# A change to a kernel

A Trainium2 kernel in Tile. Each change is traced through the code before it is run; then its result is given, and at the end why.

## The reference

~~~python
import jax, jax.numpy as jnp
from jax import lax
import numpy as np
D_MODEL = 1024
BATCH = 1
SEQ = 1024
DEPTH = 1
CHUNK = 64
N_LEFT_CHUNKS = 8
HEAD_DIM = 64
N_HEADS_A = 8
N_HEADS_B = 8
WIDTH_A = N_HEADS_A * HEAD_DIM
WIDTH_B = N_HEADS_B * HEAD_DIM
MIX_WIDTH = WIDTH_A + WIDTH_B
MAX_REL = 128
Q_BLOCK = 128
D_FF = 2816
CONV_WIDTH = 3
EPS = 1e-6
NEG_INF = -1e30
kernel_name = "hybrid_chunked_stickbreaking_convffn"
def rmsnorm(x, g):
    xf = x.astype(jnp.float32)
    y = xf * lax.rsqrt(jnp.mean(xf * xf, axis=-1, keepdims=True) + EPS)
    return (y * g.astype(jnp.float32)).astype(x.dtype)
def chunked_attention(q, k, v, bias_table):
    B, S, H, D = q.shape
    nc = S // CHUNK
    band = (N_LEFT_CHUNKS + 1) * CHUNK
    qc = q.reshape(B, nc, CHUNK, H, D)
    def gather_band(t):
        tc = t.reshape(B, nc, CHUNK, H, D)
        tp = jnp.pad(tc, ((0, 0), (N_LEFT_CHUNKS, 0), (0, 0), (0, 0), (0, 0)))
        return jnp.concatenate([tp[:, j:j + nc] for j in range(N_LEFT_CHUNKS + 1)], axis=2)
    kb = gather_band(k)
    vb = gather_band(v)
    scores = jnp.einsum('bnqhd,bnkhd->bnhqk', qc, kb).astype(jnp.float32) * (D ** -0.5)
    qi = jnp.arange(CHUNK)
    kj = jnp.arange(band)
    dist = N_LEFT_CHUNKS * CHUNK + qi[:, None] - kj[None, :]
    rel_idx = jnp.clip(dist, -MAX_REL, MAX_REL) + MAX_REL
    bias = bias_table[:, rel_idx].astype(jnp.float32)
    key_chunk = jnp.arange(nc)[:, None] - N_LEFT_CHUNKS + (kj // CHUNK)[None, :]
    valid = key_chunk >= 0
    scores = jnp.where(valid[None, :, None, None, :], scores + bias[None, None], NEG_INF)
    p = jax.nn.softmax(scores, axis=-1).astype(v.dtype)
    o = jnp.einsum('bnhqk,bnkhd->bnqhd', p, vb)
    return o.reshape(B, S, H * D)
def stick_breaking_attention(q, k, v):
    B, S, H, D = q.shape
    scale = D ** -0.5
    outs = []
    for blk in range(S // Q_BLOCK):
        q0 = blk * Q_BLOCK
        kv_len = q0 + Q_BLOCK
        qb = q[:, q0:kv_len]
        kb = k[:, :kv_len]
        vb = v[:, :kv_len]
        z = jnp.einsum('bqhd,bkhd->bhqk', qb, kb).astype(jnp.float32) * scale
        t_idx = q0 + jnp.arange(Q_BLOCK)[:, None]
        s_idx = jnp.arange(kv_len)[None, :]
        causal = s_idx < t_idx
        log_beta = jax.nn.log_sigmoid(z)
        log_1m = jnp.where(causal, log_beta - z, 0.0)
        suffix = lax.cumsum(log_1m, axis=log_1m.ndim - 1, reverse=True) - log_1m
        a = jnp.where(causal, jnp.exp(log_beta + suffix), 0.0).astype(v.dtype)
        outs.append(jnp.einsum('bhqk,bkhd->bqhd', a, vb))
    o = jnp.concatenate(outs, axis=1)
    return o.reshape(B, S, H * D)
def conv_gated_mlp(h, w_ffn_in, conv_w, conv_b, w_ffn_out):
    u = h @ w_ffn_in
    c = u.shape[-1]
    u = lax.conv_general_dilated(
        u, conv_w[:, None, :], window_strides=(1,), padding=[(CONV_WIDTH - 1, 0)],
        dimension_numbers=('NWC', 'WIO', 'NWC'), feature_group_count=c) + conv_b
    gate, val = jnp.split(u, 2, axis=-1)
    return (jax.nn.silu(gate) * val) @ w_ffn_out
def setup_inputs(seed: int = 0) -> dict:
    key = jax.random.key(seed)
    ks = jax.random.split(key, 16)
    f32 = jnp.float32
    x = jax.random.normal(ks[0], (BATCH, SEQ, D_MODEL), f32)
    norm1_g = 1.0 + 0.02 * jax.random.normal(ks[1], (DEPTH, D_MODEL), f32)
    w_in = jax.random.normal(ks[2], (DEPTH, D_MODEL, 3 * MIX_WIDTH), f32) * D_MODEL ** -0.5
    rel_bias = 0.1 * jax.random.normal(ks[3], (DEPTH, N_HEADS_A, 2 * MAX_REL + 1), f32)
    norm_a_g = 1.0 + 0.02 * jax.random.normal(ks[4], (DEPTH, WIDTH_A), f32)
    norm_b_g = 1.0 + 0.02 * jax.random.normal(ks[5], (DEPTH, WIDTH_B), f32)
    w_out = jax.random.normal(ks[6], (DEPTH, MIX_WIDTH, D_MODEL), f32) * MIX_WIDTH ** -0.5
    norm2_g = 1.0 + 0.02 * jax.random.normal(ks[7], (DEPTH, D_MODEL), f32)
    w_ffn_in = jax.random.normal(ks[8], (DEPTH, D_MODEL, 2 * D_FF), f32) * D_MODEL ** -0.5
    conv_w = jax.random.normal(ks[9], (DEPTH, CONV_WIDTH, 2 * D_FF), f32) * CONV_WIDTH ** -0.5
    conv_b = 0.01 * jax.random.normal(ks[10], (DEPTH, 2 * D_FF), f32)
    w_ffn_out = jax.random.normal(ks[11], (DEPTH, D_FF, D_MODEL), f32) * D_FF ** -0.5
    final_g = 1.0 + 0.02 * jax.random.normal(ks[12], (D_MODEL,), f32)
    return {"x": x, "norm1_g": norm1_g, "w_in": w_in, "rel_bias": rel_bias,
            "norm_a_g": norm_a_g, "norm_b_g": norm_b_g, "w_out": w_out,
            "norm2_g": norm2_g, "w_ffn_in": w_ffn_in, "conv_w": conv_w,
            "conv_b": conv_b, "w_ffn_out": w_ffn_out, "final_g": final_g}
def reference(x, norm1_g, w_in, rel_bias, norm_a_g, norm_b_g, w_out,
              norm2_g, w_ffn_in, conv_w, conv_b, w_ffn_out, final_g):
    B, S, _ = x.shape
    for l in range(DEPTH):
        h = rmsnorm(x, norm1_g[l])
        proj = h @ w_in[l]
        qa, ka, va, qb, kb, vb = jnp.split(
            proj, [WIDTH_A, 2 * WIDTH_A, 3 * WIDTH_A,
                   3 * WIDTH_A + WIDTH_B, 3 * WIDTH_A + 2 * WIDTH_B], axis=-1)
        to_heads = lambda t, nh: t.reshape(B, S, nh, HEAD_DIM)
        ya = chunked_attention(to_heads(qa, N_HEADS_A), to_heads(ka, N_HEADS_A),
                               to_heads(va, N_HEADS_A), rel_bias[l])
        yb = stick_breaking_attention(to_heads(qb, N_HEADS_B), to_heads(kb, N_HEADS_B),
                                      to_heads(vb, N_HEADS_B))
        mixed = jnp.concatenate([rmsnorm(ya, norm_a_g[l]), rmsnorm(yb, norm_b_g[l])], axis=-1)
        x = x + mixed @ w_out[l]
        x = x + conv_gated_mlp(rmsnorm(x, norm2_g[l]), w_ffn_in[l], conv_w[l], conv_b[l], w_ffn_out[l])
    return rmsnorm(x, final_g)
_drawn_inputs = setup_inputs
def setup_inputs(seed=0):
    import zlib
    import numpy as np
    out = dict(_drawn_inputs(seed))
    spreads = {}
    factors = {'norm_a_g': 5.319, 'norm_b_g': 5.129, 'norm2_g': 5.023, 'conv_b': 8.0, 'final_g': 2.887}
    for name, (base, spread) in spreads.items():
        noise = np.random.default_rng([zlib.crc32(name.encode()), seed]).standard_normal(out[name].shape)
        drawn = base * np.exp(spread * noise) if base else spread * noise
        out[name] = __import__('jax').numpy.asarray(drawn.astype(out[name].dtype))
    for name, factor in factors.items():
        out[name] = (out[name] * factor).astype(out[name].dtype)
    return out
~~~

## The kernel

This version passes the check below. Parts that the changes do not touch are left out, as marked.

~~~python
from contextlib import ExitStack, contextmanager
import concourse.bass as bass
import concourse.tile as tile
from concourse import mybir
from concourse._compat import with_exitstack
from concourse.masks import make_identity
F32 = mybir.dt.float32
F32R = mybir.dt.float32r
BF16 = mybir.dt.bfloat16
AF = mybir.ActivationFunctionType
ALU = mybir.AluOpType
AX = mybir.AxisListType
P = 128
T = 1024
D = 1024
KT = 8
G = 2
GW = 512
FF = 2816
NF = FF // P
EPS = 1e-6
NEG = -1e30
EMAX = float(2.0 ** 60)
K_ORDER = (tuple(range(8)), (0, 4, 1, 5, 2, 6, 3, 7))
RING = 7
POOL_I = (0, 3, 6)
T_SLOTS = {
    "t2": ("s0", "s1", "s2", "s3"), "t3": ("s11", "s6", "x0", "x1"), "t4": ("x2", "x4", "x5", "h0"),
}
CHUNKS = (range(5), range(5, 10))
LAST = ((0, 3), (3, 6), (6, 8))
POOLD = (2, 6)
POOLM = (2,)
RATE_B, LEAD_B = 32.0, 8.0
RATES_A, LEAD_A = (27.0, 27.0, 27.5, 28.5), 4.0
DRAIN = 1.6
PAUSE = 0.66
LATE = 3
SQ_LAG = 2
WARM = 10
TAIL_A = (6, 8, 4)
# ... lines 42 to 44 left out
C_N = 216
def r32(ap):
    return ap.bitcast(F32)
# ... lines 48 to 60 left out
):
    nc = tc.nc
    V, S, PE, GP = nc.vector, nc.scalar, nc.tensor, nc.gpsimd
    cp = ctx.enter_context(tc.tile_pool(name="cp", bufs=1))
    wp = ctx.enter_context(tc.tile_pool(name="wp", bufs=2))
    ps = ctx.enter_context(tc.tile_pool(name="ps", bufs=2, space=bass.MemoryType.PSUM))
    dp = ctx.enter_context(tc.tile_pool(name="dp", bufs=1, space=bass.MemoryType.DRAM))
    pools = {}
    @contextmanager
    def stage(name):
        with tc.tile_pool(
            name=f"{name}p", bufs=2, space=bass.MemoryType.PSUM, reuse_waits="tile"
        ) as pools["psum"]:
            with tc.tile_pool(name=f"{name}s", bufs=2, reuse_waits="tile") as pools["sbuf"]:
                yield
    def big(name):
        return pools["psum"].tile([P, 2 * GW], F32, tag="big", name=name)
    def zbank(name):
        return pools["psum"].tile([P, GW], F32, tag="z", name=name, bufs=4)
    def med(name):
        return ps.tile([P, GW], F32, tag="med", name=name)
    def pj(name):
        return ps.tile([P, GW], F32, tag="pj", name=name)
    def one(tag, name, dt=F32, shape=(P, T), pool=cp):
        return pool.tile(list(shape), dt, tag=tag, name=name)
    cst = one("cst", "cst", shape=(P, C_N))
    nc.scalar.dma_start(cst, consts)
    def c1(off):
        return cst[:, off : off + 1]
# ... lines 90 to 96 left out
    tmpc = tmp_pool.enter_context(tc.tile_pool(name="tp", bufs=1)).tile([P, 2 * P], F32, tag="tmpc", name="tmpc")
# ... lines 98 to 122 left out
    def sub(out, a, b, eng=None):
        (eng or V).tensor_tensor(out=out, in0=a, in1=r32(b), op=ALU.subtract)
    def split(hi, lo, src, eng=None):
        S.copy(hi, src)
        sub(lo, src, hi, eng)
    def weights(src, name, pool=wp, tags=("wh", "wl"), eng=None, raw=None, lo_eng=None, bufs=None):
        if raw is None:
            raw = wp.tile([P, D], F32, tag="wr", name=f"{name}_r", bufs=1)
        if src is not None:
            (eng or nc.sync).dma_start(raw, src)
        hi = pool.tile([P, D], F32R, tag=tags[0], name=f"{name}_h", bufs=bufs)
        lo = pool.tile([P, D], F32R, tag=tags[1], name=f"{name}_l", bufs=bufs)
        split(hi, lo, raw, lo_eng)
        return hi, lo
    def rows(g):
        return slice(g * GW, (g + 1) * GW)
    def mm3(outs, wh, wl, sl, mh, ml, first, last, groups=(0, 1)):
        for i, (w, t) in enumerate(((wh, mh), (wh, ml), (wl, mh))):
            for o, g in zip(outs, groups):
                PE.matmul(
                    o, w[:, sl], t[:, rows(g)],
                    start=first and i == 0, stop=last and i == 2,
                )
    def cols(k):
        return slice(k * P, (k + 1) * P)
    def root(r, sums, width):
        S.activation(r, sums, AF.Sqrt, bias=eps, scale=1.0 / width)
        V.reciprocal(r, r)
    def totals(sums, nc_, name):
        o = med(f"{name}_ms")
        for n, s in enumerate(sums):
            for c in range(nc_):
                PE.matmul(
                    o[:, 2 * c : 2 * c + 2], s[:, cols(c)], ones[:, :2],
                    start=n == 0 and c == 0, stop=n == len(sums) - 1, skip_group_check=True,
                )
        return o[:, : 2 * nc_].rearrange("p (c u) -> p c u", u=2)[:, :, 0]
    def rstd(sums, c0, c1, width, rn, name):
        root(rn[:, c0:c1], totals(sums, c1 - c0, name), width)
    def across(ob, rn, c0, c1):
        for c in range(c0, c1):
            PE.transpose(ob[:, cols(c - c0)], rn[:, c : c + 1].to_broadcast([P, P]), ident)
    def spread(rn, c0, c1, rb, name):
        ob = med(f"{name}_rb")[:, : (c1 - c0) * P]
        across(ob, rn, c0, c1)
        S.copy(rb, ob)
    def hpair(k, name, tags=None):
        th, tl = tags or (f"h{k}", f"l{k}")
        return one(th, f"{name}h{k}", F32R), one(tl, f"{name}l{k}", F32R)
# ... lines 172 to 174 left out
    with tc.tile_pool(name="kp", bufs=2) as kp:
        rb1 = kp.tile([P, T], F32, tag="rb", name="rb1", bufs=1)
        def work(tag, name, dt=F32):
            return pools["sbuf"].tile([P, 2 * GW], dt, tag=tag, name=name)
        def half_work(tag, name, dt=F32, bufs=4):
            return pools["sbuf"].tile([P, GW], dt, tag=tag, name=name, bufs=bufs)
        def slot(k, name, dt=F32):
            return one(f"x{k}", name, dt, pool=cp if k < 8 else kp) if k < 8 else kp.tile(
                [P, T], dt, tag=f"x{k}", name=name, bufs=1
            )
# ... lines 185 to 188 left out
        zero = kp.tile([P, 2 * GW], BF16, tag="tmp", name="zero")
        V.memset(zero, 0.0)
        warm = pj("warm")
        for _ in range(WARM):
            PE.matmul(warm, zero[:, :P], zero[:, :GW], start=True, stop=True)
        def preload(src, name, tag, pool=wp, tags=("wh", "wl"), bufs=None):
            return weights(src, name, pool, tags, raw=work(tag, f"{name}_r"), bufs=bufs)
        halves = (slice(0, GW), slice(GW, T))
        raw = work("wa", "q0_r")
        pre = {12: (wp.tile([P, D], F32R, tag="wh", name="q0_h"), wp.tile([P, D], F32R, tag="wl", name="q0_l"))}
# ... lines 199 to 204 left out
        def enter(k, r):
            a, b, t = hh[k][:, r], hl[k][:, r], xin[k][:, r]
            S.activation(a, t, AF.Copy, scale=c1(C_G1 + k))
            V.scalar_tensor_tensor(
                out=b, in0=t, scalar=c1(C_G1 + k), in1=r32(a), op0=ALU.mult, op1=ALU.subtract
            )
        def square(k):
            t = xin[k]
            if k % 2:
                GP.tensor_tensor(out=t, in0=t, in1=t, op=ALU.mult)
            else:
                S.activation(t, t, AF.Square)
            if k < 2:
                sums.append(t)
            else:
                V.tensor_tensor(out=sums[k % 2], in0=sums[k % 2], in1=t, op=ALU.add)
# ... lines 221 to 240 left out
        V.tensor_tensor(out=sums[0], in0=sums[0], in1=sums[1], op=ALU.add)
        pre[0] = preload(w_v[0], "v0_0", "wa", kp, ("y1", "y2"), 1)
        pre[1] = preload(w_v[1], "v0_1", "wb", kp, ("x10", "x11"), 1)
        def project(ct, outs, name):
            wh, wl = weights(w_in[ct], name, lo_eng=GP)
            for g in range(G):
                for k in range(KT):
                    mm3(outs[g : g + 1], wh, wl, cols(k), hh[k], hl[k], k == 0, k == KT - 1, (g,))
                    yield 0.65
        def scaled(o, g, scale, name):
            f = kp.tile([P, GW], F32, tag="tmp", name=f"{name}_f{g}")
            V.scalar_tensor_tensor(
                out=f, in0=o, scalar=scale, in1=rb1[:, rows(g)], op0=ALU.mult, op1=ALU.mult
            )
            return f
        A, B = slice(0, 64), slice(64, 128)
        qk_of, v_of = {}, {}
        def stack_q(n, outs):
            s = 6 * (n % 2)
            qa, qb = slot(s, f"qa{n}", F32R), slot(s + 1, f"qb{n}", F32R)
            for g in range(G):
                f, r = scaled(outs[g], g, 0.125, f"q{n}"), rows(g)
                S.copy(qa[A, r], f[A, :])
                S.copy(qb[B, r], f[B, :])
                sub(qa[B, r], f[A, :], qa[A, r])
                sub(qb[A, r], f[B, :], qb[B, r])
                yield
            qk_of[n] = [qa, qb]
# ... lines 269 to 310 left out
        def project_v(n):
            u0 = 2 * (n // 2)
            us = [pre[i] if n == 0 else weights(w_v[u0 + i], f"v{n}_{i}", lo_eng=GP) for i in range(2)]
            for i in range(2):
                v_of[n + i] = kp.tile([P, T], F32, tag="v", name=f"v{n + i}", bufs=4)
# ... lines 316 to 337 left out
        HS = (A, B)
        class BlockB:
            def __init__(self, n, g, j):
                self.n, self.g, self.j, self.nm = n, g, j, f"b{n}_{g}_{j}"
                self.d = j - 4 * g
                self.c0 = 0 if self.d < 0 else min(self.d, 2) * P
                self.w = GW - self.c0
                self.cost = self.w / 4864
# ... lines 346 to 376 left out
            def suffix(self):
# ... lines 378 to 382 left out
                pair = pool.tile([P, 2 * GW], F32, tag=tag, name=f"a{nm}", bufs=1)
# ... lines 384 to 396 left out
                if j > 0:
                    self.e = kp.tile([P, GW], F32, tag="eb", name=f"e{nm}")
# ... lines 399 to 416 left out
        def load_bias(p):
            bias = kp.tile([P, 2, 2 * P], F32, tag="eb", name=f"bias{p}")
            nc.sync.dma_start(bias, toep[:, 2 * p : 2 * p + 2, :])
            for h in range(2):
                V.tensor_scalar(
                    out=bias[:, h, :], in0=bias[:, h, :], scalar1=c1(C_TB + 2 * p + h),
                    scalar2=None, op0=ALU.subtract,
                )
                GP.memset(bias[0:64, h, 192:256], NEG)
            return bias
        class BlockA:
            def __init__(self, p, i):
                self.p, self.i, self.n = p, i, p + 4
                self.nk = min(i + 1, 5)
                self.j0 = i + 1 - self.nk
                self.cost = self.nk / 30
                self.pr = [None, None]
            def scores(self, h):
# ... lines 435 to 455 left out
                st = kp.tile([P, 4], F32, tag="st", name=f"st{nm}", bufs=4)
# ... lines 457 to 460 left out
                pr = pools["sbuf"].tile([P, 5 * P], F32, tag="ws", name=f"p{nm}", bufs=3)
# ... lines 462 to 471 left out
            def turn(self, h):
                nk, nm = self.nk, f"a{self.p}_{self.i}"
                m = min(nk, 4)
                if h == 0:
                    self.pt = pools["sbuf"].tile([P, 10, P], F32, tag="pt", name=f"pt{nm}")
# ... lines 477 to 485 left out
            def output(self):
                p, i, nk, j0 = self.p, self.i, self.nk, self.j0
                v = v_of[self.n]
                if i % 4 == 0:
                    yq_of[p] = kp.tile([P, GW], F32, tag="sq", name=f"yq{p}_{i}", bufs=1)
# ... lines 491 to 501 left out
                if i == 3:
                    yh[p] = kp.tile([P, T], F32R, tag=f"y{p}", name=f"yh{p}", bufs=1)
                    if p < 2:
                        yl[p] = work("wq", f"yl{p}", F32R)
                    else:
                        yl[p] = kp.tile([P, T], F32R, tag="v", name=f"yl{p}", bufs=4)
# ... lines 508 to 514 left out
        x2, yh, yl, yb_of, yq_of, bias_of = {}, {}, {}, {}, {}, {}
        rbb_of, sq_of = {}, {}
        def gained(i, y, rb, g):
            r = rows(g)
            V.scalar_tensor_tensor(
                out=y, in0=y, scalar=c1(C_GY + i), in1=rb[:, r], op0=ALU.mult, op1=ALU.mult
            )
            split(yh[i][:, r], yl[i][:, r], y, GP)
        def spread_b():
            rbb = kp.tile([P, T], F32, tag="v", name="rbb", bufs=4)
            for g in range(G):
                spread(rn2, 4 * g, 4 * g + 4, rbb[:, rows(g)], f"nb_{g}")
            return rbb
        def prepare_b(rbb, g):
            for i in range(4, 8):
                if g == 0:
                    yh[i], yl[i] = hpair(i, "y")
                y = kp.tile([P, GW], F32, tag="tmp", name=f"yb{i}_{g}")
                nc.sync.dma_start(y, spill[i - 4][:, rows(g)])
                gained(i, y, rbb, g)
                yield PAUSE
        def out_part(wh, wl, base, d, g, name):
            o = pj(f"{name}_{d}_{g}")
            for k in range(base, base + 4):
                off = (k - base) * 256 + (d % 2) * P
                mm3([o], wh, wl, slice(off, off + P), yh[k], yl[k], k == base, k == base + 3, (g,))
                if k < base + 3:
                    yield 0.65
            if base == 0:
                f = kp.tile([P, GW], F32, tag="tmp", name=f"{name}f_{d}_{g}")
                V.tensor_tensor(out=f, in0=o, in1=rba[:, rows(g)], op=ALU.mult)
                o = f
            V.tensor_tensor(out=x2[d][:, rows(g)], in0=x2[d][:, rows(g)], in1=o, op=ALU.add)
            yield 0.65
        def out_b(dps, before_g1=()):
            for dp in dps:
                wh, wl = weights(w_out[dp], f"wob{dp}")
                ds = (2 * dp, 2 * dp + 1)
                for d in ds:
                    x2[d] = one(X2_TAGS[d], f"x2_{d}")
                    nc.sync.dma_start(x2[d], xT[d])
                for g in range(G):
                    if g == 1 and dp == dps[0]:
                        yield from before_g1
                    for d in ds:
                        yield from out_part(wh, wl, 4, d, g, "pb")
# ... lines 561 to 582 left out
        at = {"qk": -1, "av": -1}
# ... lines 584 to 601 left out
        def run(amount):
            done[0] -= amount
            while done[0] < 0:
                c = next(fill, None)
                if c is None:
                    done[0] = 0.0
                    return
                done[0] += c
        def need(n):
            def missing():
                return len(qk_of.get(n, ())) < 6 or n not in v_of
            while missing():
                c = next(fill)
                if c is not None:
                    done[0] += c
                elif missing():
                    raise RuntimeError("the filler waits for attention that waits for it")
        spill = [dp.tile([P, T], F32, tag=f"s{n}", name=f"spill{n}") for n in range(4)]
        x2_d = [dp.tile([P, T], F32, tag=f"x2{d}", name=f"x2d{d}") for d in range(KT)]
        with stage("b"):
# ... lines 622 to 625 left out
            for b in range(len(blocks) + 2):
                cur = blocks[b] if b < len(blocks) else None
                step = (cur.cost * RATE_B if cur else DRAIN) / 3
                if cur:
                    if cur.g == 0 and cur.j == 0:
                        need(cur.n)
                        yb_of[cur.n] = kp.tile([P, T], F32, tag=f"y{(0, 1, 2, 1)[cur.n]}", name=f"y{cur.n}", bufs=1)
# ... lines 633 to 656 left out
        def add_last(g):
            a = rn3[:, 4 * g : 4 * g + 4]
            V.tensor_tensor(out=a, in0=a, in1=totals([yq_of[3]], 4, f"na{g}"), op=ALU.add)
        bias_of[0] = load_bias(0)
        for b in range(len(blocks) + 2):
# ... lines 662 to 690 left out
            for h in range(2):
# ... lines 692 to 694 left out
                if ending and h == 0:
# ... lines 696 to 698 left out
                    if ending.i % 4 == 3:
                        p, r = ending.p, rows(ending.i // 4)
                        yq = yq_of[p]
                        if p == 0:
                            if ending.i == 3:
                                sq_of[0] = kp.tile([P, T], F32, tag="y3", name="sq_a", bufs=1)
# ... lines 705 to 718 left out
        rba = kp.tile([P, T], F32, tag="rb", name="rba", bufs=1)
# ... lines 720 to 727 left out
        def norm_part(d, r, accs, pool, name):
            x2_part(x2, d, r, accs, pool, name)
        def x2_part(x2, d, r, accs, pool, name, sq=None):
            own = KT - len(accs)
            if d == 0 or d > own:
                S.activation(accs[max(d - own, 0)], x2[d][:, r], AF.Square)
            else:
                if sq is None:
                    sq = pool.tile([P, GW], F32, tag="sq", name=f"{name}_sq{d}", bufs=1)
                sq = sq[:, : r.stop - r.start]
                S.activation(sq, x2[d][:, r], AF.Square)
                GP.tensor_tensor(out=accs[0], in0=accs[0], in1=sq, op=ALU.add)
        wa = [
            weights(w_out[4 + dp], f"woa{dp}", pool, (hi, lo), bufs=bufs)
            for dp, (pool, hi, lo, bufs) in enumerate((
                (wp, "wh", "wl", None), (wp, "wh", "wl", None),
                (kp, "x8", "x9", 1), (kp, "x10", "x11", 1),
            ))
        ]
        acc0 = kp.tile([P, 2 * GW], F32, tag="v", name="n2_acc0", bufs=4)
        accs = {0: [acc0[:, rows(i)] for i in range(2)]}
        hp2 = [None] * KT
        def second_norm(g):
            r = rows(g)
            rstd(accs[g], 4 * g, 4 * g + 4, D, rn1, f"n2_{g}")
            yield
            ob = med(f"n2_{g}_rb")
            across(ob, rn1, 4 * g, 4 * g + 4)
            for k in K_ORDER[g]:
                if g == 0:
                    hp2[k] = hpair(k, "h2", H2_TAGS.get(k))
                f = x2[k][:, r]
                V.scalar_tensor_tensor(
                    out=f, in0=f, scalar=c1(C_G2 + k), in1=ob, op0=ALU.mult, op1=ALU.mult
                )
                split(hp2[k][0][:, r], hp2[k][1][:, r], f)
                yield
        own_order = tc.manual_schedule(engines={V.engine, S.engine, GP.engine})
        norms = [second_norm(g) for g in range(G)]
        up_w = {}
        def first_weights(ct):
            up_w[ct] = weights(None, f"up{ct}", raw=up_r[ct])
        for g in range(G):
            if g == 1:
                at1 = wp.tile([P, 2 * GW], F32, tag="wr", name="n2_at1", bufs=1)
                accs[1] = [at1[:, rows(i)] for i in range(2)]
                up_r = {ct: kp.tile([P, D], F32, tag="v", name=f"up{ct}_r", bufs=4) for ct in (0, NF)}
                for ct in (0, NF):
                    nc.sync.dma_start(up_r[ct], w_up[ct])
                own_order.__enter__()
            for d in range(KT):
                for _ in out_part(*wa[d // 2], 0, d, g, "pa"):
                    pass
                nc.sync.dma_start(x2_d[d][:, rows(g)], x2[d][:, rows(g)])
                norm_part(d, rows(g), accs[g], kp, f"n2_{g}")
                for _ in range((0, (1, 1, 1, 1, 1, 1, 1, 2)[d])[g]):
                    next(norms[0])
                if g == 1 and d == 4:
                    first_weights(0)
        first_weights(NF)
        a_stage.__exit__(None, None, None)
    with stage("ffn"):
        fp = pools["sbuf"]
        lo, hi = halves
        def at(slot, name, dt=F32):
            pool = wp if slot == "wr" else fp if slot[0] == "s" else cp
            return pool.tile([P, T], dt, tag=slot, name=name, bufs=1)
        def minus(out, a, b, eng):
            eng.tensor_tensor(out=out, in0=a, in1=b, op=ALU.subtract)
        def plus(out, a, b, eng):
            eng.tensor_tensor(out=out, in0=a, in1=b, op=ALU.add)
        def piece(src, name, eng=None):
            h, l = [fp.tile([P, GW], F32R, tag=t, name=f"{name}{t}", bufs=RING) for t in ("ph", "pl")]
            split(h, l, src, eng)
            return h, l
        def conv(ct, o, t):
            S.activation(t, o, AF.Identity, bias=c1(C_CB + ct), scale=c1(C_W2 + ct))
            for lag, c in ((1, C_W1), (2, C_W0)):
                V.scalar_tensor_tensor(
                    out=t[:, lag:], in0=o[:, : T - lag], scalar=c1(c + ct),
                    in1=t[:, lag:], op0=ALU.mult, op1=ALU.add,
                )
        act_d = [dp.tile([P, T], F32, tag=f"a{f}", name=f"act{f}") for f in range(NF)]
        tt, up_p, up_raw = {}, {}, {}
        scratch = [at(f"s{12 + i}", f"scr{i}") for i in range(2)]
        RAWS = (("s4", "s5"), ("wr", "x3"))
        def load_up(f):
            up_raw[f] = [at(t, f"up{ct}_r") for t, ct in zip(RAWS[f % 2], (f, NF + f))]
            for t, ct in zip(up_raw[f], (f, NF + f)):
                nc.sync.dma_start(t, w_up[ct])
        def prepare_up(f):
            g, v = up_raw.pop(f)
            wh, wl = [wp.tile([P, D], F32R, tag=t, name=f"up{f}{t}") for t in ("wh", "wl")]
            split(wh, wl, g, V)
            p = up_p[f] = {"a11": (wh[:, lo], wl[:, lo]), "a12": (wh[:, hi], wl[:, hi])}
            if f == 3:
                yield
            e = V if f < 4 else GP
            plus(v[:, lo], v[:, lo], v[:, hi], e)
            minus(g[:, lo], v[:, lo], g[:, lo], e)
            minus(g[:, hi], g[:, hi], g[:, lo], V)
            if f == 2:
                p["s4"] = piece(g[:, hi], f"us4_{f}")
            p["s2"] = piece(g[:, lo], f"us2_{f}", e)
            if f < 4:
                yield
            minus(g[:, lo], v[:, hi], g[:, lo], V)
            p["s3"] = piece(g[:, lo], f"us3_{f}", e)
            if f > 3:
                yield
            p["s1"] = piece(v[:, lo], f"us1_{f}", e)
            if f > 2:
                yield
            p["a22"] = piece(v[:, hi], f"ua22_{f}", e)
            yield
            if f > 2:
                p["s4"] = piece(g[:, hi], f"us4_{f}", e)
                yield
        def raw_t1(k):
            return scratch[k // 2][:, halves[k % 2]]
        def combine(what, k):
            a, b, t1 = x2[k], x2[k + 4], raw_t1(k)
            if what == "t2":
                minus(t1, a[:, hi], a[:, lo], V)
                minus(a[:, hi], b[:, hi], a[:, hi], V)
                minus(b[:, hi], b[:, hi], t1, V)
            if what == "t4":
                minus(b[:, lo], b[:, lo], b[:, hi], V)
            src = {"t2": b[:, hi], "t3": a[:, hi], "t4": b[:, lo]}[what]
            t = tt[what, k] = at(T_SLOTS[what][k], f"{what}_{k}", F32R)
            S.copy(t[:, lo], src)
            return lambda: sub(t[:, hi], src, t[:, lo])
        def combine_all(what):
            low = None
            for k in range(4):
                nxt = combine(what, k)
                if low:
                    low()
                low = nxt
            low()
        def right(what, k):
            if (what, k) in tt:
                t = tt[what, k]
                return t[:, lo], t[:, hi]
            pair, r = {
                "b11": (hp2[k], lo), "t1": (hp2[k], hi), "b21": (hp2[k + 4], lo),
                "b22": (hp2[k + 4], hi),
            }[what]
            return pair[0][:, r], pair[1][:, r]
        def product(o, f, left, what, start=True):
            wh, wl = up_p[f].pop(left)
            for k in range(4):
                bh, bl = right(what, k)
                for i, (w, t) in enumerate(((wh, bh), (wh, bl), (wl, bh))):
                    PE.matmul(
                        o, w[:, cols(k)], t, start=start and k == 0 and i == 0,
                        stop=k == 3 and i == 2, skip_group_check=True,
                    )
        def finish(f, cg, cv):
            gt, vt = at("s9", f"gt{f}"), at(("s10", "l0")[f % 2], f"vt{f}")
            conv(f, cg, gt)
            conv(NF + f, cv, vt)
            S.activation(gt, gt, AF.Silu)
            V.tensor_tensor(out=vt, in0=vt, in1=gt, op=ALU.mult)
            nc.sync.dma_start(act_d[f], vt)
        def up_first():
            o = {(g, ct): zbank(f"u{ct}_{g}") for g in range(G) for ct in (0, NF)}
            c = {f: (at("s7", f"cg{f}"), at("s8", f"cv{f}")) for f in (0,)}
            raws = [at(t, f"up1_r{i}") for i, t in enumerate(("s9", "s10"))]
            for t, ct in zip(raws, (1, NF + 1)):
                nc.sync.dma_start(t, w_up[ct])
            load_up(2)
            w1 = [[], []]
            def weights1(n):
                w1[n] += [piece(raws[n][:, r], f"up1_{n}{i}") for i, r in enumerate(halves)]
            def plain(o, w, k, g, first, last, r=None):
                wh, wl = w
                for i, (a, t) in enumerate(((wh, 0), (wh, 1), (wl, 0))):
                    PE.matmul(
                        o, a[:, cols(k if r is None else r)], hp2[k][t][:, rows(g)],
                        start=first and i == 0, stop=last and i == 2,
                    )
            n = 0
            for ct in (0, NF):
                for k in range(KT):
                    if n == 4:
                        next(norms[1])
                        weights1(0)
                    if 7 <= n <= 14:
                        next(norms[1])
                    plain(o[0, ct], up_w[ct], k, 0, k == 0, k == KT - 1)
                    n += 1
                S.copy(c[0][ct // NF][:, lo], o[0, ct])
            for i, k in enumerate(K_ORDER[1]):
                for ct in (0, NF):
                    plain(o[1, ct], up_w[ct], k, 1, i == 0, i == KT - 1)
            weights1(1)
            combine_all("t2")
            for ct in (0, NF):
                S.copy(c[0][ct // NF][:, hi], o[1, ct])
            nxt = prepare_up(2)
            next(nxt)
            finish(0, *c[0])
            combine_all("t3")
            c[1] = (at("s7", "cg1"), at("s8", "cv1"))
            for n, bank in enumerate((med, pj)):
                os = [bank(f"u1_{n}{g}") for g in range(G)]
                for k in range(KT):
                    for g in range(G):
                        plain(os[g], w1[n][k // 4], k, g, k == 0, k == KT - 1, k % 4)
                for g in range(G):
                    S.copy(c[1][n][:, rows(g)], os[g])
                if n == 0:
                    next(nxt)
            return c[1]
        def up_second(nxt, before):
            f = 2
            a, x = (zbank(f"u2_{n}") for n in ("a", "x"))
            p1 = fp.tile([P, GW], F32, tag="eb", name="p1_2", bufs=1)
            product(a, f, "a11", "b11")
            S.copy(p1, a)
            for k in range(4):
                split(hp2[k][0][:, hi], hp2[k][1][:, hi], raw_t1(k))
            combine_all("t4")
            product(x, f, "s4", "b22")
            product(a, f, "a12", "b21", False)
            u2, u3, u4 = scratch[0][:, lo], scratch[1][:, lo], scratch[1][:, hi]
            next(nxt)
            finish(1, *before)
            cg, cv = at("s7", f"cg{f}"), at("s8", f"cv{f}")
            S.copy(cg[:, lo], a)
            b = med("u2_b")
            product(b, f, "s2", "t2")
            plus(u2, p1, b, V)
            next(nxt)
            c = pj("u2_c")
            product(c, f, "s3", "t3")
            plus(u3, u2, c, V)
            next(nxt)
            e = zbank("u2_e")
            product(e, f, "s1", "t1")
            plus(cv[:, hi], u3, e, V)
            plus(u4, u2, e, V)
            next(nxt)
            d = pj("u2_d")
            product(d, f, "a22", "t4")
            plus(cv[:, lo], u3, d, V)
            plus(cg[:, hi], u4, x, V)
            next(nxt)
            finish(f, cg, cv)
        def up_pair(f, after):
            cg, cv = at("s7", f"cg{f}"), at("s8", f"cv{f}")
            r = halves[f % 2]
            u2, u3 = scratch[0][:, r], scratch[1][:, r]
            a, e = zbank(f"u{f}_a"), zbank(f"u{f}_e")
            p1 = fp.tile([P, GW], F32, tag="eb", name=f"p1_{f}", bufs=1)
            product(a, f, "a11", "b11")
            S.copy(p1, a)
            after(0)
            b = med(f"u{f}_b")
            product(b, f, "s2", "t2")
            plus(u2, p1, b, V)
            after(1)
            c = pj(f"u{f}_c")
            product(c, f, "s3", "t3")
            plus(u3, u2, c, V)
            after(2)
            product(e, f, "s1", "t1")
# ... lines 996 to 1008 left out
        dn_raw, where, n_piece, halves_of = {}, {}, [0], {}
        def load_down(p, what, slot):
            f = 2 * p + what // 2
            t = at(slot, f"dr{p}_{what}")
            nc.sync.dma_start(t, act_d[f] if what % 2 else w_dn[f])
            dn_raw[p, what], where[p, what] = t, slot
        def high(src, name):
            n = n_piece[0] % (RING + 4)
            n_piece[0] += 1
            if n < RING:
                h, l = [fp.tile([P, GW], F32R, tag=t, name=f"{name}{t}", bufs=RING) for t in ("ph", "pl")]
            else:
                if (n - RING) % 2 == 0:
                    halves_of[0] = [
                        wp.tile([P, D], F32R, tag=t, name=f"{name}{t}") for t in ("wh", "wl")
# ... lines 1024 to 1060 left out
        dn_p, x2n, u2n, bank = {}, [None] * KT, [], {}
        def banks(which):
            n = len(bank)
            if which:
                return [med(f"dm{n}_{i}") for i in range(2)] + [pj(f"dj{n}_{i}") for i in range(2)]
            return [zbank(f"dz{n}_{i}") for i in range(4)]
        def collect(c, i, o, m):
            if i in (0, 5):
                u = u2n[m // 2][:, halves[m % 2]]
                if (c, i) == (0, 0):
                    S.copy(u, o[m])
                else:
                    plus(u, u, o[m], V)
            else:
                x, r = {1: (4, hi), 2: (0, lo), 3: (0, hi), 4: (4, hi), 6: (4, lo)}[i]
                plus(x2n[x + m][:, r], x2n[x + m][:, r], o[m], V)
        def spread_u2(d, r, m):
            u = u2n[m // 2][:, halves[m % 2]]
            plus(x2n[d + m][:, r], x2n[d + m][:, r], u, V)
# ... lines 1080 to 1082 left out
        def step_down():
            e = next(ready, None)
            now = prepare_down(e) if e else None
            if now:
                next(now)
            if "low" in steps:
                next(steps.pop("low"))
            if now:
                steps["low"] = now
# ... lines 1092 to 1094 left out
        def freed(i, p):
            if p < 5:
                free = {5: (1, 0), 6: (3, 2)}.get(i, ())
                if i == 6 and p:
                    return
                for n in free:
                    if waiting:
                        load_down(*waiting.pop(0), where[p, n])
            elif i == 5 and p in (5, 6):
                f = 2 * NP + p - 5
                last_x[f] = [at(where[p, n], f"lx{f}_{n}", F32R) for n in (1, 0)]
                late.append(lambda f=f: split(*last_x[f], last_raw[f][1]))
        NP = 10
        last_w, last_x, last_raw = {}, {}, {}
        def load_last():
            for n, f in enumerate((2 * NP, 2 * NP + 1)):
                last_raw[f] = [at(where[1 + n, k], f"lr{f}_{k}") for k in (2, 3)]
                for t, src in zip(last_raw[f], (w_dn[f], act_d[f])):
                    nc.sync.dma_start(t, src)
                last_w[f] = [at(where[3 + n, k], f"lw{f}_{k}", F32R) for k in (2, 3)]
                late.append(lambda f=f: split(*last_w[f], last_raw[f][0]))
        def last_down(chunk, x2):
            accs = [
                at(where[1 + i // 2, 2 + i % 2], f"n3_acc{i}") for i in range(4)
            ]
            res = [
                at(where[7, i], f"res{i}").rearrange("p (d t) -> p d t", d=4) for i in range(2)
            ]
            sqs = [at(where[8, i], f"n3_sq{i}") for i in range(2)]
            def final(c0, c_end):
                sl = slice(c0 * P, c_end * P)
                rstd([a[:, sl] for a in accs], c0, c_end, D, rn2, f"n3_{c0}")
                yield
                n = (c_end - c0) * P
                ob = zbank(f"n3_{c0}_rb")[:, :n]
                across(ob, rn2, c0, c_end)
                rb = fp.tile([P, GW], F32, tag="eb", name=f"n3_{c0}_rbs", bufs=1)[:, :n]
                S.copy(rb, ob)
                pool_d = POOLD if c_end == KT else POOLM
                for d in sorted(range(KT), key=lambda d: d not in pool_d):
                    x = x2[d][:, sl]
                    y = res[d // 4][:, d % 4, :] if c_end == KT else x
                    if d in pool_d:
                        GP.tensor_tensor(out=y, in0=x, in1=rb, op=ALU.mult)
                    else:
                        V.scalar_tensor_tensor(
                            out=y, in0=x, scalar=c1(C_GF + d), in1=ob, op0=ALU.mult, op1=ALU.mult
                        )
                    if c_end < KT:
                        nc.sync.dma_start(outT[d][:, sl], y)
                    if d not in pool_d:
                        yield
            def go(steps):
                for _ in range(steps):
                    while todo and next(todo[0], 1):
                        todo.pop(0)
            todo = []
            for c0, c_end in LAST:
                sl = slice(c0 * P, c_end * P)
                for d in range(KT):
                    o = (med if d % 2 else pj)(f"dnl_{d}_{c0}")[:, : (c_end - c0) * P]
                    for n, f in enumerate(chunk):
                        (wh, wl), (xh, xl) = last_w[f], last_x[f]
                        for i, (w, t) in enumerate(((wh, xh), (wh, xl), (wl, xh))):
                            PE.matmul(
                                o, w[:, cols(d)], t[:, sl], start=n == 0 and i == 0,
                                stop=n == len(chunk) - 1 and i == 2,
                            )
                    V.tensor_tensor(out=x2[d][:, sl], in0=x2[d][:, sl], in1=o, op=ALU.add)
                    x2_part(x2, d, sl, [a[:, sl] for a in accs], None, f"n3_{c0}", sqs[d % 2][:, :GW])
                    if d in (POOLD if c_end == KT else POOLM):
                        S.activation(x2[d][:, sl], x2[d][:, sl], AF.Copy, scale=c1(C_GF + d))
                    if d > 0:
                        go(2 if d == KT - 1 else 1)
                todo.append(final(c0, c_end))
            go(20)
            for i in range(2):
                nc.sync.dma_start(outT[4 * i : 4 * i + 4, :, sl].rearrange("d p t -> p d t"), res[i])
        before = up_first()
        load_up(3)
        nxt = prepare_up(3)
        up_second(nxt, before)
        own_order.__exit__(None, None, None)
        for f in range(3, NF):
            load = f + 1 < NF
            if load:
                load_up(f + 1)
                nxt = prepare_up(f + 1)
                def after(n, nxt=nxt):
                    if n in (0, 1, 3, 4):
                        next(nxt)
            else:
                for n, slot in enumerate(("wr", "x3", "s4", "s5")):
                    load_down(0, n, slot)
                def after(n):
                    if n == 1:
                        for p, slots in ((1, ("s0", "s1")), (2, ("s2", "s3"))):
                            for k in range(2):
                                load_down(p, k, slots[k])
# ... lines 1194 to 1213 left out
        for n, (c, i, p) in enumerate(entries):
            ps_ = CHUNKS[c]
            if p == ps_[0]:
# ... lines 1217 to 1222 left out
                if (c, i) == (0, 2):
                    waiting += [(q, k) for q in range(5, 10) for k in (0, 1)]
                    for pair in early:
                        for slot in pair:
                            load_down(*waiting.pop(0), slot)
                    waiting += [(q, 2) for q in range(5, 10)] + [(q, 3) for q in range(5, 10)]
                if (c, i) == (1, 0):
                    load_last()
            o = bank[c, i]
            (xh, xl), (wh, wl) = dn_p.pop((i, p))
            for m in range(4):
                for j, (w, t) in enumerate(((wh, xh), (wh, xl), (wl, xh))):
                    PE.matmul(
                        o[m], w[:, cols(m)], t,
# ... lines 1237 to 1239 left out
            for _ in range(2 if n < len(entries) - 5 else 5):
                if late:
                    late.pop(0)()
            step_down()
            if p == ps_[-1]:
# ... lines 1245 to 1250 left out
        for do in late:
            do()
        down_order.__exit__(None, None, None)
        with tc.manual_schedule(engines={V.engine, GP.engine}):
            last_down([2 * NP, 2 * NP + 1], x2n)
    pe_order.__exit__(None, None, None)
def _layout(inputs):
    import numpy as np
    def a(name):
        return np.asarray(inputs[name])
    def cols(v):
        return v.reshape(-1, P).T
    def tiles(w):
        k, n = w.shape
        return w.reshape(k // P, P, n // P, P).transpose(2, 1, 0, 3).reshape(n // P, P, k)
# ... lines 1266 to 1290 left out
def kernel(**inputs):
# ... lines 1292 to 1296 left out
    for name, v in _layout(inputs).items():
        v = _np.ascontiguousarray(v)
        arrays[f"in_{name}_dram"] = v
        args.append(
            nc.dram_tensor(f"in_{name}_dram", v.shape, mybir.dt.from_np(v.dtype), kind="ExternalInput").ap()
        )
    out = nc.dram_tensor("out_0_dram", (KT, P, T), F32, kind="ExternalOutput").ap()
# ... lines 1304 to 1308 left out
~~~

## The check

Each version is built for the chip and then run in the instruction-level simulator with its race detector on. The run must end, and the outputs must be finite and agree with the reference within bounds. A version can fail by a data race, a semaphore race, a deadlock, NaN or inf, wrong values, a read of memory that it has not written, or a refusal by the build. The simulator fills memory that was never written with NaN and refuses most reads of bytes that still belong to an earlier tile. Tile gives a tile its slot at its first write; tiles of one tag take their slots in the order in which the code first writes them, while other ready work may be reordered; a deadlock over slots is found when the kernel is built.

## Change 1, to the kernel above

~~~diff
--- before.py
+++ after.py
@@ -762,7 +762,6 @@
                 )
                 split(hp2[k][0][:, r], hp2[k][1][:, r], f)
                 yield
-        own_order = tc.manual_schedule(engines={V.engine, S.engine, GP.engine})
         norms = [second_norm(g) for g in range(G)]
         up_w = {}
         def first_weights(ct):
@@ -774,6 +773,9 @@
                 up_r = {ct: kp.tile([P, D], F32, tag="v", name=f"up{ct}_r", bufs=4) for ct in (0, NF)}
                 for ct in (0, NF):
                     nc.sync.dma_start(up_r[ct], w_up[ct])
+                loads_order = tc.manual_schedule(engines={nc.sync.engine})
+                loads_order.__enter__()
+                own_order = tc.manual_schedule(engines={V.engine, S.engine, GP.engine})
                 own_order.__enter__()
             for d in range(KT):
                 for _ in out_part(*wa[d // 2], 0, d, g, "pa"):
@@ -817,30 +819,36 @@
                 nc.sync.dma_start(t, w_up[ct])
         def prepare_up(f):
             g, v = up_raw.pop(f)
-            wh, wl = [wp.tile([P, D], F32R, tag=t, name=f"up{f}{t}") for t in ("wh", "wl")]
-            split(wh, wl, g, V)
-            p = up_p[f] = {"a11": (wh[:, lo], wl[:, lo]), "a12": (wh[:, hi], wl[:, hi])}
-            if f == 3:
+            p = up_p[f] = {}
+            e = V if f < 5 else GP
+            def first():
+                wh, wl = [wp.tile([P, D], F32R, tag=t, name=f"up{f}{t}") for t in ("wh", "wl")]
+                split(wh, wl, g, V)
+                p["a11"], p["a12"] = (wh[:, lo], wl[:, lo]), (wh[:, hi], wl[:, hi])
+            first()
+            if f == 4:
                 yield
-            e = V if f < 4 else GP
             plus(v[:, lo], v[:, lo], v[:, hi], e)
             minus(g[:, lo], v[:, lo], g[:, lo], e)
+            if f > 4:
+                p["s2"] = piece(g[:, lo], f"us2_{f}", e)
             minus(g[:, hi], g[:, hi], g[:, lo], V)
-            if f == 2:
+            if f == 3:
                 p["s4"] = piece(g[:, hi], f"us4_{f}")
-            p["s2"] = piece(g[:, lo], f"us2_{f}", e)
-            if f < 4:
+            if f < 5:
+                p["s2"] = piece(g[:, lo], f"us2_{f}")
+            if f == 4:
                 yield
             minus(g[:, lo], v[:, hi], g[:, lo], V)
             p["s3"] = piece(g[:, lo], f"us3_{f}", e)
-            if f > 3:
+            if f > 4:
                 yield
             p["s1"] = piece(v[:, lo], f"us1_{f}", e)
-            if f > 2:
+            if f > 3:
                 yield
             p["a22"] = piece(v[:, hi], f"ua22_{f}", e)
             yield
-            if f > 2:
+            if f > 3:
                 p["s4"] = piece(g[:, hi], f"us4_{f}", e)
                 yield
         def raw_t1(k):
@@ -851,19 +859,19 @@
                 minus(t1, a[:, hi], a[:, lo], V)
                 minus(a[:, hi], b[:, hi], a[:, hi], V)
                 minus(b[:, hi], b[:, hi], t1, V)
-            if what == "t4":
-                minus(b[:, lo], b[:, lo], b[:, hi], V)
             src = {"t2": b[:, hi], "t3": a[:, hi], "t4": b[:, lo]}[what]
             t = tt[what, k] = at(T_SLOTS[what][k], f"{what}_{k}", F32R)
             S.copy(t[:, lo], src)
             return lambda: sub(t[:, hi], src, t[:, lo])
         def combine_all(what):
             low = None
+            for k in range(4 if what == "t4" else 0):
+                minus(x2[k + 4][:, lo], x2[k + 4][:, lo], x2[k + 4][:, hi], V)
             for k in range(4):
-                nxt = combine(what, k)
+                nxt = None if what == "t4" else combine(what, k)
                 if low:
                     low()
-                low = nxt
+                low = nxt or combine(what, k)
             low()
         def right(what, k):
             if (what, k) in tt:
@@ -925,51 +933,65 @@
             combine_all("t2")
             for ct in (0, NF):
                 S.copy(c[0][ct // NF][:, hi], o[1, ct])
-            nxt = prepare_up(2)
-            next(nxt)
+            raws2 = up_raw.pop(2)
             finish(0, *c[0])
+            w2 = [weights(None, "up2", raw=raws2[0])]
             combine_all("t3")
-            c[1] = (at("s7", "cg1"), at("s8", "cv1"))
-            for n, bank in enumerate((med, pj)):
+            def product_1(n, bank):
                 os = [bank(f"u1_{n}{g}") for g in range(G)]
                 for k in range(KT):
                     for g in range(G):
                         plain(os[g], w1[n][k // 4], k, g, k == 0, k == KT - 1, k % 4)
                 for g in range(G):
                     S.copy(c[1][n][:, rows(g)], os[g])
+            c[1] = (at("s7", "cg1"), at("s8", "cv1"))
+            product_1(0, med)
+            w2.append(weights(None, f"up{NF + 2}", raw=raws2[1]))
+            load_up(3)
+            combine_all("t4")
+            product_1(1, pj)
+            finish(1, *c[1])
+            nxt = prepare_up(3)
+            c[2] = (at("s7", "cg2"), at("s8", "cv2"))
+            for n in range(2):
+                os = [zbank(f"u2_{n}{g}") for g in range(G)]
+                for k in range(KT):
+                    for g in range(G):
+                        plain(os[g], w2[n], k, g, k == 0, k == KT - 1)
                 if n == 0:
                     next(nxt)
-            return c[1]
+                for g in range(G):
+                    S.copy(c[2][n][:, rows(g)], os[g])
+            return c[2]
         def up_second(nxt, before):
-            f = 2
-            a, x = (zbank(f"u2_{n}") for n in ("a", "x"))
-            p1 = fp.tile([P, GW], F32, tag="eb", name="p1_2", bufs=1)
+            f = 3
+            a, x = (zbank(f"u3_{n}") for n in ("a", "x"))
+            p1 = fp.tile([P, GW], F32, tag="eb", name="p1_3", bufs=1)
             product(a, f, "a11", "b11")
             S.copy(p1, a)
             for k in range(4):
                 split(hp2[k][0][:, hi], hp2[k][1][:, hi], raw_t1(k))
-            combine_all("t4")
             product(x, f, "s4", "b22")
             product(a, f, "a12", "b21", False)
-            u2, u3, u4 = scratch[0][:, lo], scratch[1][:, lo], scratch[1][:, hi]
+            u2, u3, u4 = scratch[0][:, hi], scratch[1][:, hi], scratch[1][:, lo]
             next(nxt)
             finish(1, *before)
             cg, cv = at("s7", f"cg{f}"), at("s8", f"cv{f}")
             S.copy(cg[:, lo], a)
-            b = med("u2_b")
+            b = med("u3_b")
             product(b, f, "s2", "t2")
             plus(u2, p1, b, V)
             next(nxt)
-            c = pj("u2_c")
+            c = pj("u3_c")
             product(c, f, "s3", "t3")
             plus(u3, u2, c, V)
             next(nxt)
-            e = zbank("u2_e")
+            e = zbank("u3_e")
             product(e, f, "s1", "t1")
             plus(cv[:, hi], u3, e, V)
             plus(u4, u2, e, V)
             next(nxt)
-            d = pj("u2_d")
+            d = pj("u3_d")
             product(d, f, "a22", "t4")
             plus(cv[:, lo], u3, d, V)
             plus(cg[:, hi], u4, x, V)
@@ -1171,11 +1193,11 @@
             for i in range(2):
                 nc.sync.dma_start(outT[4 * i : 4 * i + 4, :, sl].rearrange("d p t -> p d t"), res[i])
         before = up_first()
-        load_up(3)
-        nxt = prepare_up(3)
+        load_up(4)
+        nxt = prepare_up(4)
         up_second(nxt, before)
         own_order.__exit__(None, None, None)
-        for f in range(3, NF):
+        for f in range(4, NF):
             load = f + 1 < NF
             if load:
                 load_up(f + 1)
@@ -1251,6 +1273,7 @@
         for do in late:
             do()
         down_order.__exit__(None, None, None)
+        loads_order.__exit__(None, None, None)
         with tc.manual_schedule(engines={V.engine, GP.engine}):
             last_down([2 * NP, 2 * NP + 1], x2n)
     pe_order.__exit__(None, None, None)
~~~

### Trace

1. Hunks in order.
- H1/H2: `own_order` is now created inside `if g == 1`, after a new `loads_order` (manual order on the sync engine) is entered. It touches issue order only.
- H3: `prepare_up` thresholds move up by one (f==2→3, f==3→4). `s2` is cut earlier for f>4. Tags `wh`, `wl` (wp, 2 slots), `ph`, `pl` (RING=7).
- H4: the `t4` subtraction moves from `combine` into `combine_all`. Touches `x2[4..7][:, lo]`, tags `x2,x4,x5,h0`.
- H5: `up_first` computes pair f=2 with plain products from `w2`, calls `finish(1, *c[1])`, returns `c[2]`. `up_second` becomes f=3, `u2,u3,u4` change halves, and `finish(1, *before)` stays as it was. Touches `wh/wl`, `z`, `s7`–`s10`, `l0`, `act_d`.
- H6: the driver loads and prepares f=4, and the loop starts at 4.
- H7: `loads_order` is exited after `down_order`.

2. Which `act_d[f]` get written? The only printed writer is `nc.sync.dma_start(act_d[f], vt)` in `finish`.
- Old: `finish(0)` in `up_first`, then `finish(1, *before)` with `before = c[1]`, then `finish(2, cg, cv)`, then the loop from 3.
- New: `finish(0, *c[0])` and `finish(1, *c[1])` in `up_first`, which ends with `return c[2]`. `up_second` runs `finish(1, *before)` with `before = c[2]`, then `finish(f, cg, cv)` with f=3. The loop runs f=4..21.
- So f=1 is finished twice, the second time on pair 2's products with the conv constants `C_W2+1`, `C_CB+1`, overwriting `act_d[1]`. No call has f=2.
- The end of `up_pair` is left out. It is unchanged, and in the old code `up_second` finished f=2 itself before `up_pair(3)`, so nothing printed gives `up_pair(4)` a reason to write `act_d[2]`.

3. Who reads `act_d[2]`? `load_down(p, what, slot)` has `f = 2 * p + what // 2` and reads `act_d[f] if what % 2`.
- (0,1)→`act_d[0]`, (0,3)→`act_d[1]`, (1,0)→`w_dn[2]`, (1,1)→`act_d[2]`.
- At f=21, `after(1)` runs `for p, slots in ((1, ("s0","s1")), (2, ...))` with k in 0,1, so `load_down(1, 1, "s1")` issues a DMA from `act_d[2]`.
- That tile, DRAM tag `a2`, has had no write. So this read meets a tile without data of its own. If the bytes flow on, they are NaN and reach `x2n` through the down products.

4. Does something stop the build earlier? The generator counts come first.
- `prepare_up(3)`: no yield at `f == 4`, `f > 4` or `f > 3`. It has one yield, after `a22`, and is advanced once (`if n == 0: next(nxt)`). All of a11, a12, s4, s2, s3, s1, a22 exist before `up_second` pops them.
- `prepare_up(4)`: yields after `first()`, after s2, after s1, after a22, after s4, five in all. `up_second` calls `next(nxt)` five times.
- f≥5: yields after s3, s1, a22, s4, four in all, matching `n in (0, 1, 3, 4)`.
- No generator runs dry.

5. The `wh/wl` ring, two slots, in order of first write: up0, up22, w2[0], w2[1], up3, up4.
- w2[0] needs up0 released. Its readers, `plain(o[1, ct], ...)`, are traced earlier. w2[1] waits on up22 in the same way.
- up3 takes w2[0]'s slot. It is traced at `next(nxt)` after the n==0 matmuls, the last readers of w2[0].
- up4 takes w2[1]'s slot at the first `next` in `up_second`, after the n==1 matmuls.
- Every reader precedes the next writer in program order, so no cycle forms here.

6. The `ph/pl` ring, seven slots.
- w1 takes pieces 0–3. f=3 takes 4 (s4), 5 (s2), 6 (s3), 7 (s1), 8 (a22). Pieces 7 and 8 reuse w1's first two, read by `product_1(0, med)` earlier.
- f=4: s2 is piece 9 (slot of 2, a w1 piece), s3 is 10 (slot of 3), s1 is 11 (slot of us4_3, read by `product(x, f, "s4", "b22")` before the first `next`).
- a22 is piece 12 (us2_3, read before the second `next`) and s4 is 13 (us3_3, read before the third).
- f=5: s2 is 14 (us1_3) and s3 is 15 (ua22_3), both read in `up_second`. s1 is 16, the slot of us2_4, cut at `after(1)` just after `product(b, f, "s2", "t2")`. The ring holds.

7. PSUM tag `z`, four banks.
- `o` takes four tiles, all copied out before c[2]. n=0 takes two banks and n=1 takes two.
- `a` and `x` reuse n=0's banks after `S.copy(c[2][0]...)`. `e` reuses a bank of n=1 after its copy.
- Each group opens with `start=first and i == 0` at k==0, and `product(a, f, "a12", "b21", False)` adds onto bits that a11 set in that bank. Accumulation is sound.

8. `combine_all("t4")` moved ahead of the t1 split: does it take a slot still in use?
- Its tags are `x2,x4,x5,h0`. `X2_TAGS` and `H2_TAGS` are left out.
- `hp2[0]` is read later through `b11` in every pair, in the old code also after `h0` was reused, so it cannot sit in `h0`.
- All four subtractions on `x2[4..7]` now come first. For t4 each `low()` runs before the next `combine`, so tile k is allocated only after `sub` of k-1 has read its source.
- The subtraction needs `b[:, hi]` after t2, and `combine_all("t2")` precedes it. The values are unchanged.

9. Scratch and raw slots.
- `raw_t1(0..3)` are consumed by the split before `u2,u3,u4` are written, whichever halves they use. `hp2[k][:, hi]` is overwritten only after the c[2] matmuls that read it.
- `load_up(3)` uses `wr`, `x3`. `at1` in `wr` was consumed by `norms[1]`, and the call follows `combine_all("t3")`.
- `load_up(4)` uses `s4,s5`, released by the w2 splits.
- `vt` for the second `finish(1)` reuses `l0` after the first store, which Tile orders, as it orders the two writes of `act_d[1]`.

10. `loads_order`. `own_order` exits first, `down_order` next, `loads_order` last, which nests. It also outlives `a_stage.__exit__`, as `own_order` already did across the same boundary. With sync DMAs held in program order, steps 5–9 found each slot's readers traced before its next writer. The builder's handling of manual order is not printed and carries no weight here.

11. Weighing. The slot rings, banks and generators close on printed lines. Two faults are certain on every schedule. `act_d[1]` is overwritten with pair 2's data under pair 1's constants, which shows only at the final comparison. `act_d[2]` is read by `load_down(1, 1, "s1")` with no writer, which is met earlier, during the last up pair. That could surface as NaN downstream or as a refusal at build, but the first event is the read of never-written memory. The forecast is a failure by that read.

Verdict before the run: it reads memory that it has not written, or goes out of bounds (chance of passing: 2 in 100).

### Result

The version produced NaN or inf.

~~~text
NonfiniteError: act2_6779 has 131072 nan elements, 100%
~~~

## Trying a fix

Step 2 found this fault. `act2_6779` is the tile that `act_d` names `act2`, and its 131072 NaN elements are all 128 by 1024 of it: `finish(1, *before)` stores pair 2 to `act_d[1]`. The repair must store it under index 2, which also selects its constants.

~~~diff
--- before.py
+++ after.py
@@ -976,5 +976,5 @@
             u2, u3, u4 = scratch[0][:, hi], scratch[1][:, hi], scratch[1][:, lo]
             next(nxt)
-            finish(1, *before)
+            finish(2, *before)
             cg, cv = at("s7", f"cg{f}"), at("s8", f"cv{f}")
             S.copy(cg[:, lo], a)
~~~

`before` is `c[2]`, so index 2 gives it the matching convolution constants and writes `act_d[2]`, while `act_d[1]` keeps the store from `finish(1, *c[1])`. The value tile moves from `l0` to `s10`, whose earlier holders, the raw weights and the tile of `finish(0, *c[0])`, have their uses traced earlier. No yield or ring count changes. The remaining risk is a wrong value that the NaN hid, or a race under the new load order; neither shows in the printed lines. Chance of passing: 93 in 100.

The patched version passed the check.

The run confirms that `finish(2, *before)` removes the NaN and that no wrong value or race was hidden behind it in the simulator; the patched version was not run on a chip. The patch cures the fault: pair 2 gets its own store and constants, and pair 1's store is no longer overwritten. It takes back no part of the change. The printed code shows no other place that needs mending.

## Why change 1 failed

The deciding rule comes from the code: every `act_d[f]` that `load_down` or `load_last` reads needs its own `finish(f)`, since that call picks both the destination and the convolution constants from `f`. Before the change `before` was `c[1]`, which made the literal 1 in `up_second` correct.

A chip would be harmed as well (not run): the down projection would take leftover DRAM bytes for one feature tile and wrong values for another.

The trace in hindsight. Steps 2 and 3 decided it and hold. Step 11 and the verdict forecast a different kind of failure: the check reported NaN or inf, not a read of unwritten memory. The message settles the doubt of step 11: the build did not refuse, and the unwritten tile surfaced as NaN. It also bears out step 2's reliance on the left-out end of `up_pair`. Step 8 inferred `hp2[0]`'s slot without `X2_TAGS` and `H2_TAGS`, and step 9 took `x3` as free without them; step 10 left the unprinted handling of manual order open. The patched version's pass is consistent with steps 4 to 10.

To carry over. When a change shifts a software pipeline by one index, list every call that writes a per-index buffer with its real index, including literal ones in unchanged context lines such as `finish(1, *before)`, and match that list against every index that is later read.
